# A change to a kernel

A Trainium2 kernel in raw Bass for eight cores. Each change is traced through the code before it is run; then its result is given, and at the end why.

## The inputs

From the reference program:

~~~python
D_MODEL = 1024
BATCH = 8
SEQ = 2048
DEPTH = 1
DEC_BATCH = 128
DEC_SEQ = 4
PAST_LEN = 16384
PAGE_SIZE = 128
D_MIX = D_MODEL
HEAD_DIM = 64
D_ATTN = D_MIX // 2
N_HEADS = D_ATTN // HEAD_DIM
N_KV_HEADS = 2
N_REP = N_HEADS // N_KV_HEADS
D_KV = N_KV_HEADS * HEAD_DIM
D_SSM = D_MIX - D_ATTN
SSM_GROUP = 16
N_SSM_GROUPS = D_SSM // SSM_GROUP
SSM_STATE = 64
WINDOW = 128
BLOCK = WINDOW
NUM_BUCKETS = 32
MAX_DISTANCE = 128
D_FF = 2816
D_IN = D_ATTN + 2 * D_KV + D_SSM
RMS_EPS = 1e-6
NEG_INF = -1e30
DT_MIN = 0.001
DT_MAX = 0.1
kernel_name = 'hymba_swa_sink_s5_macaron_step'
def setup_inputs(seed: int = 0) -> dict:
    key = jax.random.key(seed)
    ks = iter(jax.random.split(key, 40))
    f32 = jnp.float32
    def nrm(shape, scale):
        return jax.random.normal(next(ks), shape, f32) * scale
    w_buf = min(WINDOW, PAST_LEN)
    L, G, P, C = DEPTH, N_SSM_GROUPS, SSM_STATE, SSM_GROUP
    inp = {}
    inp['x_prompt'] = nrm((BATCH, SEQ, D_MODEL), 1.0)
    inp['x_sample'] = nrm((DEC_BATCH, DEC_SEQ, D_MODEL), 1.0)
    inp['cache_k'] = nrm((L, DEC_BATCH, w_buf, N_KV_HEADS, HEAD_DIM), 1.0)
    inp['cache_v'] = nrm((L, DEC_BATCH, w_buf, N_KV_HEADS, HEAD_DIM), 1.0)
    inp['state_ssm_re'] = nrm((L, DEC_BATCH, G, P), 0.3)
    inp['state_ssm_im'] = nrm((L, DEC_BATCH, G, P), 0.3)
    inp['rel_bias'] = nrm((NUM_BUCKETS, N_HEADS), 0.5)
    inp['ffn1_norm'] = 1.0 + nrm((L, D_MODEL), 0.01)
    inp['ffn1_w_gate'] = nrm((L, D_MODEL, D_FF), D_MODEL ** -0.5)
    inp['ffn1_w_up'] = nrm((L, D_MODEL, D_FF), D_MODEL ** -0.5)
    inp['ffn1_w_down'] = nrm((L, D_FF, D_MODEL), D_FF ** -0.5)
    inp['mix_norm'] = 1.0 + nrm((L, D_MODEL), 0.01)
    inp['w_in'] = nrm((L, D_MODEL, D_IN), D_MODEL ** -0.5)
    inp['sinks'] = nrm((L, N_HEADS), 0.5)
    inp['log_dt'] = jax.random.uniform(next(ks), (L, G), f32, math.log(DT_MIN), math.log(DT_MAX))
    inp['a_re'] = -0.5 + nrm((L, G, P), 0.01)
    inp['a_im'] = math.pi * jnp.arange(P, dtype=f32) + nrm((L, G, P), 0.01)
    inp['b_re'] = nrm((L, G, P, C), (2.0 * C) ** -0.5)
    inp['b_im'] = nrm((L, G, P, C), (2.0 * C) ** -0.5)
    inp['c_re'] = nrm((L, G, C, P), (2.0 * P) ** -0.5)
    inp['c_im'] = nrm((L, G, C, P), (2.0 * P) ** -0.5)
    inp['d_skip'] = nrm((L, D_SSM), 0.5)
    inp['w_glu'] = nrm((L, D_SSM, D_SSM), D_SSM ** -0.5)
    inp['b_glu'] = nrm((L, D_SSM), 0.01)
    inp['w_out'] = nrm((L, D_MIX, D_MODEL), D_MIX ** -0.5)
    inp['ffn2_norm'] = 1.0 + nrm((L, D_MODEL), 0.01)
    inp['ffn2_w_gate'] = nrm((L, D_MODEL, D_FF), D_MODEL ** -0.5)
    inp['ffn2_w_up'] = nrm((L, D_MODEL, D_FF), D_MODEL ** -0.5)
    inp['ffn2_w_down'] = nrm((L, D_FF, D_MODEL), D_FF ** -0.5)
    inp['final_norm'] = 1.0 + nrm((D_MODEL,), 0.01)
    return inp
~~~

## The kernel

This version passes the check below. Parts that the changes do not touch are left out, as marked.

~~~python
import contextlib
import numpy as np
import concourse.bass as bass
import concourse.mybir as mybir
from concourse.ap import AP as _AP
from concourse.bass_utils import run_bass_kernel_spmd
F32 = mybir.dt.float32
BF16 = mybir.dt.bfloat16
I32 = mybir.dt.int32
AF = mybir.ActivationFunctionType
ALU = mybir.AluOpType
NCORES = 8
D = 1024
KC = 8
DFF = 2816
NJ = 22
NJH = 11
# ... lines 18 to 21 left out
BLK_TILE = [0, 0, 0, 0, 1, 1, 1, 1, 2, 2, 2, 3, 3, 3, 4, 4, 4]
HALF = [[0, 1], [2, 3, 4]]
HBASE = [0, 1024]
HLEN = [1024, 1088]
HN = 256
# ... lines 27 to 63 left out
    def add(self, name, step):
        sig = Sig(self.es.enter_context(self.nc.semaphore("s_" + name)), step)
        self.every.append(sig)
        return sig
    def dma(self, name):
        if name not in self.dmas:
            self.dmas[name] = self.add("d_" + name, 16)
        return self.dmas[name]
# ... lines 72 to 75 left out
    def matmul(self, *a, **k):
        return self
# ... lines 78 to 84 left out
    def wait_ge(self, sig, key):
        if self.counting:
            return
        v = sig.at[key]
        if self.upto.get(sig, 0) < v:
            self.upto[sig] = v
            self.e.wait_ge(sig.sem, v)
    def after(self, toks):
        for sig, key in toks:
            self.wait_ge(sig, key)
# ... lines 95 to 100 left out
    def pump(self, us, cap=1e9):
        if self.done:
            return
        self.credit = min(self.credit + us * self.rate, cap)
        while self.credit > 0:
            try:
                c = next(self.gen)
            except StopIteration:
                self.done = True
                return
            if c is None:
                self.credit = min(self.credit, 0.0)
                return
            self.credit -= c
# ... lines 115 to 119 left out
class Mem:
# ... lines 121 to 168 left out
        self.ud = self.nc.dram_tensor("scr_u", [2, 4, 4, 32, 4, 272], BF16).ap()
        self.tabd = self.nc.dram_tensor("scr_tab", [8, 128, 2, 2, HN], F32).ap()
    def alloc(self):
# ... lines 172 to 174 left out
        self.hB = sb("hB_s", [128, KC * 1088], BF16)
# ... lines 176 to 180 left out
        self.BzU = self.BzR[:].rearrange("p a b r g q -> p (a b r g q)").rearrange("p (k l r n) -> p k l r n", k=4, l=4, r=2)
        self.ux = sb("ux_s", [128, 4, HN], BF16)
# ... lines 183 to 187 left out
        self.x0 = sb("x0_s", [128, 16, 2, 16], F32)
# ... lines 189 to 197 left out
        self.BT = sb("BT_s", [128, 2, 8, 128], BF16)
        self.ident = sb("ident_s", [128, 128], BF16)
        self.ones1 = sb("ones1_s", [128, 64], BF16)
        self.BTsc = sb("BTsc_s", [128, 2, 16, 4, 4], BF16)
        self.BTsn = sb("BTsn_s", [128, 4, 64], BF16)
        self.ES = sb("ES_s", [128, 4], F32)
# ... lines 204 to 210 left out
        self.ps = [self.es.enter_context(nc.psum_tensor("ps%d" % i, [128, 512], F32))[:] for i in range(6)]
# ... lines 212 to 215 left out
        self.sg = [self.sgt[:, 0:512], self.sgt[:, 512:1024]]
        self.pT = [self.sgt[:, 256 * i:256 * i + 256].bitcast(BF16) for i in range(4)]
        self.rt = [self.rtt[:, 0:512], self.rtt[:, 512:1024]]
# ... lines 219 to 224 left out
        self.kT = m[:, 9792:11904]
        self.vtok = m[:, 11904:14080].rearrange("p (b n) -> p b n", n=128)
        self.hf = [self.hA[:, :], self.hB[:, :]]
        self.h3 = [self.hA[:, :].rearrange("p (k t) -> p k t", k=KC), self.hB[:, :].rearrange("p (k t) -> p k t", k=KC)]
        self.a3 = self.aT[:, :].rearrange("p (j t) -> p j t", j=NJH)
# ... lines 230 to 237 left out
        for half in range(2):
# ... lines 239 to 244 left out
            self.Xb.append([v2(w[:, 5120 + 520 * i:5120 + 520 * i + 520]) for i in range(5)] + [v2(self.xbx[:, :])])
            self.gt.append(w[:, 0:4096].bitcast(F32).rearrange("p (o n) -> p o n", o=4))
            self.wo_own.append([w[:, (7 - c) * HLEN[half]:(7 - c) * HLEN[half] + 1024] for c in range(2)])
        wB = self.hB[:, 5640:7688].bitcast(F32)
        self.sq4 = [wB[:, 256 * i:256 * i + 256].rearrange("p (a b) -> p a b", a=16) for i in range(4)]
        self.uxs = self.hB[:, 7720:7976].rearrange("p (k l b) -> p k l b", k=4, l=4)
        self.cKT = self.hB[:, 4096:6144].rearrange("p (b n) -> p b n", n=128)
        self.cV = self.hB[:, 6144:8192].rearrange("p (b n) -> p b n", n=128)
        S = self.hB[:, :].bitcast(F32)
        self.jota = S[:, 0:256].bitcast(I32)
# ... lines 255 to 297 left out
    def xpart(self, ap, ti, k0, nk, o=0, n=None):
# ... lines 299 to 301 left out
    def xs(self, kc, ti, o=0, n=None):
# ... lines 303 to 315 left out
def xtok(S, st, kc, ti, o=0):
# ... lines 317 to 319 left out
def sqtok(S, gi, kc, ti, o=0):
    return (S.sqd if gi == 0 and ti < 2 and kc % 2 else S.sqa), (gi, kc, ti, o)
class Plan:
    def __init__(self, S, pace):
        self.S = S
        self.pace = pace
        self.steps = []
        self.bank = [[] for _ in range(8)]
        self.sg = [[], []]
        self.rt = [[], []]
        self.hfree = [[], []]
# ... lines 331 to 334 left out
        for f, half in ((0, 0), (0, 1), (1, 0), (1, 1)):
# ... lines 336 to 343 left out
        self.slot_no = 0
        self.ycount = 0
        self.mixed_end = None
        self.h_done = None
# ... lines 348 to 354 stand in the diff
    def wload(self, after=()):
        if self.nxt < len(self.items):
# ... lines 357 to 359 left out
            self.add('wload', m, ('ring', i), self.items[m], list(self.ring[i]) + list(after))
# ... lines 361 to 375 left out
    def load_x(self, ti, k0, nk, after=()):
        self.add('x', ti, k0, nk, list(after))
        return self.S.dma("x%d%d" % (ti, k0)), 0
    def square(self, gi, kc, ti, eng='act', o=0, n=None):
# ... lines 380 to 384 left out
        for _ in self.norm_fin(gi, ti, bank):
            pass
    def norm_fin(self, gi, ti, bank, o=0, n=None):
        S = self.S
        n = TT[ti][1] if n is None else n
        rb = (ti + (o > 0)) % 2
        self.add('ms', gi, ti, bank, o, n, rb, self.bank[bank], self.rt[rb])
        self.bank[bank] = [(S.ln, (gi, ti, o))]
# ... lines 393 to 398 left out
        for ti in HALF[1]:
# ... lines 400 to 402 left out
        for i, ti in enumerate(HALF[1]):
            yield from self.norm_fin(0, ti, 6 + i % 2)
    def final_gen(self, half):
        for i, ti in enumerate(HALF[half]):
            yield None
            yield from self.final_tile(ti, 6 + i % 2)
    def final_tile(self, ti, bank, o=0, n=None):
# ... lines 410 to 417 left out
    def ffn(self, f, half, pre=None, last=False):
        S = self.S
# ... lines 420 to 484 left out
    def down(self, f, half, h, c, ti, wt, b, o=0, n=None):
        n = TT[ti][1] if n is None else n
        st = 1 + h + 3 * f
        key = (st, c, ti, o)
        self.add('down', key, (f, half, h), wt, b, n, self.bank[b])
        self.bank[b] = [(self.S.res, key)]
# ... lines 491 to 494 left out
        for k, (ti, o, n) in enumerate(((2, 0, 384), (3, 0, 384), (4, 0, 192), (4, 192, 128))):
# ... lines 496 to 512 left out
        S = self.S
# ... lines 514 to 532 left out
        for st, h, us in self.ffn(0, 0, pre={1: lambda: self.norm_now(0, 1, 7)}):
# ... lines 534 to 553 left out
        for st, h, us in self.ffn(1, 1, last=True):
# ... lines 555 to 561 left out
    def mixed(self, half, main):
        inp = Stream(self.inproj(half), 2.5)
        ssm = Stream(self.ssm(half), 0.85)
        att = Stream(self.attention(half), 1.0)
# ... lines 566 to 569 left out
        self.no_y = False
        for st, h, us in main:
            self.slot_no += 1
            if (st, h) != stage:
# ... lines 574 to 579 left out
                elif stage == ('d', 0):
                    att.drain()
# ... lines 582 to 590 left out
            if stage == ('g', 0):
                if not inp.done:
                    if n == 10:
                        inp.drain()
# ... lines 595 to 602 stand in the diff
                ssm.rate = 0.4
                ssm.pump(us, cap=3.0)
                ssm.rate = 0.85
            elif stage == ('g', 1):
                ssm.pump(us, cap=4.0)
            else:
                if us > 1.0:
# ... lines 610 to 612 left out
        S = self.S
# ... lines 614 to 627 left out
        S = self.S
# ... lines 629 to 636 left out
        self.hfree[1] = [(S.dma('tabo%d' % i), it) for i, it in ((0, 6), (1, 7), (2, 5))]
        self.tabs_out = list(self.hfree[1])
    def inproj(self, half):
        S = self.S
# ... lines 641 to 647 left out
        gs = []
        for i, ti in enumerate(tiles[:2]):
# ... lines 650 to 653 left out
        for _ in gs[0]:
# ... lines 655 to 669 left out
        for i, ti in enumerate(tiles):
            if i == 1:
                for g in gs[1:]:
                    for _ in g:
                        pass
                bk = [4, 5, 6, 7]
            for kt in range(4):
                t_last = group('u', kt, ti, S.uev)
                if ti == tiles[-1]:
                    self.add('u_out', half, kt)
                yield 1.75 * TT[ti][1] / 512.0
        for i in range(2):
            self.add('win', half, 'q%d' % (2 + i), [t_last])
        for ti in tiles:
            group('k', 0, ti, S.kev)
            yield 1.75 * TT[ti][1] / 512.0
        for blk in (range(8) if half == 0 else range(8, 17)):
            b = bk[cnt % len(bk)]
            cnt += 1
            self.add('vproj', half, blk, b, self.bank[b])
            self.bank[b] = [(S.kvo, blk) if blk >= 15 else (S.vev, blk)]
# ... lines 691 to 696 left out
        self.hfree[half] = [t_last]
        if half == 1:
# ... lines 699 to 741 stand in the diff
            self.step_post()
    def step_post(self):
        for g in list(self.post):
# ... lines 745 to 748 left out
    def tick(self):
        if self.slot_no != self.post_slot:
            self.post_slot = self.slot_no
            self.step_post()
# ... lines 753 to 759 stand in the diff
            for i in range(1, 5):
                xb[i] = xb[i] + [(S.supd, 1)]
        self.add('tab', half, 0, tab[0] + self.tabs_out)
# ... lines 763 to 778 stand in the diff
            for pl in range(4):
                xb[(4 * kt + pl) % 6] = [(S.y, (half, kt, 'x'))]
            yield from self.gelu(half, kt)
        def chain(pr):
            b = pr % 2
            self.add('chain', half, pr, 0, free)
# ... lines 785 to 797 left out
            if pr + 2 < 16:
                self.add('tab', half, pr + 2, [(S.ssm, (half, pr, 'c'))] + self.tabs_out)
            yield 0.72
            self.add('chain', half, pr, 7, xb[pr % 6])
# ... lines 802 to 831 stand in the diff
                while self.no_y:
                    yield None
                    self.tick()
                self.post.append(y_gen(pr // 4))
                self.post_slot = self.slot_no
        while self.post:
            yield None
            self.tick()
# ... lines 840 to 845 left out
    def gelu(self, half, kt):
        S = self.S
        self.add('gelu', half, kt, 0, self.rt[0] + self.rt[1])
# ... lines 849 to 853 left out
        self.bank[6] = self.bank[7] = [(S.gel, (half, kt))]
        self.rt = [[(S.gel, (half, kt))], [(S.gel, (half, kt))]]
    def ssm_sample(self):
        S = self.S
        free = list(self.hfree[1])
# ... lines 859 to 864 stand in the diff
        self.add('s_add')
        self.bank[6] = [(S.supd, 1)]
        yield
        for kt in range(4):
            self.add('s_y', kt, self.bank[7], self.rt[0])
            yield
        self.add('s_gelu', 0)
        yield
        self.add('s_gelu', 1)
        self.bank[7] = [(S.sgel, 3)]
        self.rt[0] = [(S.sgel, 3)]
    def mix_tail(self, half):
        S = self.S
        tiles = HALF[half]
        if half == 1:
# ... lines 880 to 885 left out
        for ti in tiles:
# ... lines 887 to 895 left out
        self.hfree[half] = gfree + self.hfree[half] + ([(S.satt, 0)] if half == 1 else [])
# ... lines 897 to 925 left out
        for i, ti in enumerate(tiles):
# ... lines 927 to 935 left out
        S = self.S
# ... lines 937 to 951 left out
        self.sg = [[(S.ssv, 0)], [(S.ssv, 0)]]
        self.bank[5] = [(S.sden, 0)]
        yield None
        self.add('s_att')
        self.rt[0] = [(S.satt, 0)]
        self.bank[4] = [(S.satt, 0)]
        yield None
class Program:
# ... lines 960 to 963 left out
        self.S = Signals(self.nc, self.es)
# ... lines 965 to 989 left out
    def tensor(self, en):
        S, m, e = self.S, self.m, en.e
        ps = m.ps
        for step in self.plan.steps:
# ... lines 994 to 1020 left out
            elif kind == 'down':
# ... lines 1022 to 1026 left out
                for jj in range(NJH):
                    en.wait_ge(S.prod, (f, half, h, jj, ti))
                    mm = e.matmul(ps[b][:, :n], w3[:, jj, :], m.as_(jj, ti)[:, o:o + n], start=jj == 0, stop=jj == NJH - 1)
                mm.then_inc(*S.down(key))
            elif kind == 'proj':
# ... lines 1032 to 1037 left out
                for kc in range(KC):
                    en.wait_ge(S.row, (1, ti, kc, 0))
                    mm = e.matmul(ps[b][:, :n], w[:, kc, :], m.hs(kc, ti), start=kc == 0, stop=kc == KC - 1)
                mm.then_inc(*S.proj(key))
            elif kind == 'vproj':
                half, blk, b, had = a
                n = 128 if blk < 16 else 64
                c0 = 0 if blk >= 15 else 128
                l0 = blk * 128 - HBASE[half]
                en.wait_ge(S.dma("win%dkv" % half), 0)
                en.after(had)
                for kc in range(KC):
                    en.wait_ge(S.row, (1, BLK_TILE[blk], kc, 0))
# ... lines 1051 to 1099 stand in the diff
                for ti in HALF[half]:
                    en.wait_ge(S.uev, (half, 'u', kt, ti))
                en.wait_ge(S.ssm, (half, 4 * kt + 3, 'l'))
                en.after(had)
                for l in range(4):
                    for r in range(2):
                        for pl in range(4):
                            pr = 4 * kt + pl
                            mm = e.matmul(m.psY[32 * pl:32 * pl + 32, l, :], m.CpR[:, pr, l, r, :], m.Xb[half][pr % 6][:, r, 0:HN],
                                          start=l % 2 == 0 and r == 0, stop=False, skip_group_check=True)
                mm.then_inc(*S.y((half, kt, 'x')))
                for l in range(4):
                    for s in range(l + 1):
                        mm = e.matmul(m.psY[:, l, :], m.Kin[:, kt, l - s, :], m.uS[kt][:, s, 0:HN], start=False, stop=s == l, skip_group_check=True)
                mm.then_inc(*S.y((half, kt, 'y')))
            elif kind == 's_z':
                had, = a
                en.wait_ge(S.dma('bzi'), (3, 3))
                en.wait_ge(S.dma('uxs'), (3, 3))
                en.after(had)
                for kt in range(4):
                    for pl in range(4):
                        for r in range(2):
                            o = 128 * kt + 32 * pl + 16 * r
                            mm = e.matmul(ps[6][:, o:o + 16], m.BzU[:, kt, pl, r, :], m.uxs[:, kt, pl, :],
# ... lines 1125 to 1166 left out
            elif kind == 's_pv':
# ... lines 1168 to 1173 left out
                for g in range(2):
# ... lines 1175 to 1179 left out
                    mm = e.matmul(ps[5][gs, 0:256], m.ones1[:, :], m.pT[g][:, 0:256], start=False, stop=True)
                mm.then_inc(*S.ssv(0))
            elif kind == 'glu':
                half, ti, had, _ = a
# ... lines 1184 to 1188 left out
                for oc in range(4):
                    en.after(had[oc])
                    for kt in range(4):
                        mm = e.matmul(ps[4 + oc][:, :n], m.wglu[:, kt, oc * 128:(oc + 1) * 128], m.yS[kt][:, l0:l0 + n], start=kt == 0, stop=kt == 3)
                    mm.then_inc(*S.glu((half, ti, oc)))
            elif kind == 'outp':
                key, half, (buf, t_w), b, had = a
                _, c, ti, _ = key
                l0, n = TT[ti][0] - HBASE[half], TT[ti][1]
                w = m.wo_own[half][buf[1]] if buf[0] == 'own' else m.wm[:, 1024 * buf[1]:1024 * buf[1] + 1024]
                w3 = w.rearrange("p (k n) -> p k n", k=8)
                en.wait_ge(*t_w)
# ... lines 1201 to 1207 stand in the diff
                    if i == 4:
                        en.wait_ge(S.gated, (half, ti, 3))
                    rhs = m.q[:, i, l0:l0 + n] if i < 4 else m.yS[i - 4][:, l0:l0 + n]
                    mm = e.matmul(ps[b][:, :n], w3[:, i, :], rhs, start=i == 0, stop=i == 7)
                mm.then_inc(*S.outp(key))
            elif kind == 'setup':
# ... lines 1214 to 1218 left out
                elif label in ('kin_pe0', 'kin_pe1', 'kin_pe2', 'kin_pe3'):
# ... lines 1220 to 1223 left out
                    for tau in range(4):
                        for r in range(2):
                            for pl in range(4):
                                mm = e.matmul(kp[32 * pl:32 * pl + 32, 4 * kt + tau, :], m.BLm[:, 4 * kt + pl, tau, r, :, :].rearrange("p g c -> p (g c)"),
                                              m.C0m[:, 4 * kt + pl, r, :, :].rearrange("p g c -> p (g c)"), start=r == 0, stop=r == 1)
                    mm.then_inc(*S.kin(kt))
    def scalar(self, en):
        S, m, e = self.S, self.m, en.e
        ps = m.ps
        for step in self.plan.steps:
# ... lines 1234 to 1244 left out
            elif kind == 'ms':
# ... lines 1246 to 1251 left out
                e.activation(out=rt[:, :n], in_=rt[:, :n], func=AF.Exp, scale=-0.5).then_inc(*S.rstd((gi, ti, o)))
            elif kind == 'pair':
                for key, s, _, _, _, sg_had in a[0]:
# ... lines 1255 to 1257 left out
                    e.activation(out=m.sg[s % 2][:, :n], in_=ps[GATE_BANK[s]][:, :n], func=AF.Silu).then_inc(*S.silu(key))
            elif kind == 'proj':
                key, b, _ = a
# ... lines 1261 to 1267 left out
                elif what == 'q':
                    en.wait_ge(S.proj, key)
                    e.activation(out=m.q[:, i, l0:l0 + n], in_=ps[b][:, :n], func=AF.Copy, scale=0.125).then_inc(*S.qev(key))
            elif kind == 'vproj':
                half, blk, b, _ = a
                if blk >= 15:
                    n = 128 if blk < 16 else 64
                    ko = m.kvbuf[:, 256 * (blk - 15):256 * (blk - 15) + 256]
                    en.wait_ge(S.vproj, blk)
# ... lines 1277 to 1293 stand in the diff
                    en.wait_ge(S.y, (half, kt, 'y'))
                    en.after(rt_had)
                    e.activation(out=m.G, in_=m.psY, func=AF.Square).then_inc(*S.gsq((half, kt)))
                elif i == 1:
                    en.wait_ge(S.gpoly, (half, kt))
                    e.activation(out=m.G, in_=m.G, func=AF.Tanh, scale=GELU_S).then_inc(*S.gtanh((half, kt)))
            elif kind == 's_y':
                kt, _, rt_had = a
# ... lines 1302 to 1306 left out
            elif kind == 's_gelu':
                if a[0] == 0:
                    en.wait_ge(S.sgpoly, 0)
                    e.activation(out=m.rtt[:, 0:256], in_=m.rtt[:, 0:256], func=AF.Tanh, scale=GELU_S).then_inc(*S.sgtanh(0))
            elif kind == 's_sc':
                _, sg_had = a
                for g in range(2):
                    en.wait_ge(S.ssc, ('c', g))
                    en.after(sg_had)
                    e.activation(out=m.pT[g][:, 0:256], in_=ps[4 + g][:, 0:256], func=AF.Exp).then_inc(*S.ssx(('c', g)))
# ... lines 1317 to 1386 left out
    def vector(self, en):
        S, m, e = self.S, self.m, en.e
        ps = m.ps
        mul, add, sub = ALU.mult, ALU.add, ALU.subtract
        setup = self.setup_dve(en)
        for step in self.plan.steps:
# ... lines 1393 to 1421 left out
            elif kind == 'down':
                key, _, _, b, n, _ = a
# ... lines 1424 to 1428 left out
            elif kind == 'outp':
                key, _, _, b, _ = a
                _, c, ti, _ = key
# ... lines 1432 to 1436 left out
            elif kind == 'proj':
                key, b, _ = a
                half, what, i, ti = key
                if what == 'k':
                    t0, n = TT[ti]
                    en.wait_ge(S.proj, key)
                    e.tensor_copy(out=m.kT[:, t0:t0 + n], in_=ps[b][:, :n]).then_inc(*S.kev(key))
            elif kind == 'vproj':
                half, blk, b, _ = a
                n = 128 if blk < 16 else 64
# ... lines 1447 to 1461 stand in the diff
                for i in range(6):
                    e.memset(m.Xb[0][i][:, :, 0:1], 0.0).then_inc(*S.xz(i))
            elif kind == 'chain':
# ... lines 1465 to 1467 left out
                C = m.tab[half][b][:, 0, :].unsqueeze(1).to_broadcast([128, 2, HN])
# ... lines 1469 to 1471 left out
                if i == 0:
# ... lines 1473 to 1475 left out
                    if pr > 0:
                        en.wait_ge(S.ssm, (half, pr - 1, 'l'))
                    e.tensor_tensor(out=P, in0=zb, in1=C, op=mul).then_inc(*S.ssm((half, pr, 'p')))
                elif i == 1:
                    en.wait_ge(S.ssm, (half, pr, 'p'))
                    e.tensor_tensor(out=Q, in0=zb, in1=T, op=mul).then_inc(*S.ssm((half, pr, 'q')))
                elif i == 2:
                    en.wait_ge(S.ssm, (half, pr, 'q'))
                    e.tensor_tensor(out=P[:, 0, :], in0=P[:, 0, :], in1=Q[:, 1, :], op=add).then_inc(*S.ssm((half, pr, 'a')))
                    e.tensor_tensor(out=P[:, 1, :], in0=P[:, 1, :], in1=Q[:, 0, :], op=sub).then_inc(*S.ssm((half, pr, 'b')))
# ... lines 1486 to 1510 left out
            elif kind == 'turned':
# ... lines 1512 to 1516 left out
                for r, (c, s, op) in enumerate(((tc, ts, sub), (ts, tc, add))):
# ... lines 1518 to 1523 left out
                    e.tensor_tensor(out=m.stI[:, r, :], in0=q0, in1=q1, op=op).then_inc(*S.turned(3 * r + 2))
            elif kind == 'gelu':
                half, kt, i, _ = a
# ... lines 1527 to 1536 left out
            elif kind == 's_rot':
                free, = a
                en.wait_ge(S.dma('ssm_in'), 15)
                e.tensor_copy(out=m.XbS[:], in_=m.x0[:]).then_inc(*S.sxb(0))
                q = m.sq4
                x0r, x0i = m.x0[:, :, 0, :], m.x0[:, :, 1, :]
                L4r = m.L4[:, 0, :].unsqueeze(2).to_broadcast([128, 16, 16])
                L4i = m.L4[:, 1, :].unsqueeze(2).to_broadcast([128, 16, 16])
                en.after(free)
                e.tensor_tensor(out=q[0], in0=x0r, in1=L4r, op=mul).then_inc(*S.sst(0))
                e.tensor_tensor(out=q[1], in0=x0i, in1=L4i, op=mul).then_inc(*S.sst(1))
                e.tensor_tensor(out=q[2], in0=x0i, in1=L4r, op=mul).then_inc(*S.sst(2))
                e.tensor_tensor(out=q[3], in0=x0r, in1=L4i, op=mul).then_inc(*S.sst(3))
            elif kind == 's_add':
                q = m.sq4
                en.wait_ge(S.sst, 3)
                e.tensor_tensor(out=q[0], in0=q[0], in1=q[1], op=sub).then_inc(*S.sst(4))
                e.tensor_tensor(out=q[2], in0=q[2], in1=q[3], op=add).then_inc(*S.sst(5))
                en.wait_ge(S.sst, 5)
                en.wait_ge(S.sxb, 0)
                en.wait_ge(S.sz, 0)
                zv = ps[6].rearrange("p (a r b) -> p a r b", a=16, r=2)
                e.tensor_tensor(out=m.x0[:, :, 0, :], in0=zv[:, :, 0, :], in1=q[0], op=add).then_inc(*S.supd(0))
                e.tensor_tensor(out=m.x0[:, :, 1, :], in0=zv[:, :, 1, :], in1=q[2], op=add).then_inc(*S.supd(1))
            elif kind == 's_gelu':
                g = m.rtt[:, 0:256]
                if a[0] == 0:
                    en.wait_ge(S.sgsq, 0)
                    e.scalar_tensor_tensor(out=g, in0=g, scalar=GELU_K, in1=ps[7][:, 0:256], op0=add, op1=mul).then_inc(*S.sgpoly(0))
# ... lines 1566 to 1577 left out
            elif kind == 's_pv':
                rt_had = a[2]
# ... lines 1580 to 1583 left out
                e.tensor_tensor(out=v4(m.rt[0][:, 0:256]), in0=v4(ps[5][:, 0:256]),
                                in1=m.ES[:].unsqueeze(1).unsqueeze(3).to_broadcast([128, 16, 4, 4]), op=add).then_inc(*S.sden(0))
# ... lines 1586 to 1598 left out
        S, m, e = self.S, self.m, en.e
        mul, add, sub = ALU.mult, ALU.add, ALU.subtract
        at = [0]
        def done(ins, key=None):
# ... lines 1603 to 1605 left out
        last = [(S.dma('ssm_in'), 15)]
        def chained():
            en.wait_ge(*last[0])
        def tt(o, x, y, op, key=None):
# ... lines 1610 to 1617 left out
        def stt(o, x, s, y, op0, op1, key=None):
            chained()
            done(e.scalar_tensor_tensor(out=o, in0=x, scalar=s, in1=y, op0=op0, op1=op1), key)
        def cp(o, x, key=None):
            chained()
            done(e.tensor_copy(out=o, in_=x), key)
        def fill(o, v, key=None):
            chained()
            done(e.memset(o, v), key)
        def cmul(o_r, o_i, a_r, a_i, b_r, b_i, t1, t2, c, first=None):
# ... lines 1628 to 1823 left out
        for kt in range(4):
# ... lines 1825 to 1828 left out
        for kt in range(4):
            stt(m.KPd[:, kt, :], m.eye, m.dsk[:, kt:kt + 1], kp[:, 4 * kt, :], mul, add)
            yield None, c
        for pl in range(4):
# ... lines 1833 to 1838 left out
        S, m, e = self.S, self.m, en.e
# ... lines 1840 to 1895 left out
    def sync(self, en):
        S, m, e = self.S, self.m, en.e
        d = m.dram
        outs = []
        for step in self.plan.steps:
# ... lines 1901 to 1918 left out
            elif kind == 'setup':
# ... lines 1920 to 1922 left out
                elif a[0] == 'kin_pe0':
                    en.wait_ge(S.dma('bzo'), 0)
                    for s in range(4):
                        for pl in range(4):
                            e.dma_start(out=m.BzU[32 * s:32 * s + 32, :, pl].rearrange("p k r n -> p k (r n)"),
                                        in_=m.bzd[pl, :, :, s, :]).then_inc(*S.dma('bzi')((s, pl)))
# ... lines 1929 to 1946 left out
            elif kind == 'u_out':
                half, kt = a
                n = HLEN[half] // 4
                for ti in HALF[half]:
# ... lines 1951 to 1961 stand in the diff
                for kt in range(4):
                    en.wait_ge(S.dma('uo%d' % kt), 1)
                    for s in range(4):
                        e.dma_start(out=m.uxs[32 * s:32 * s + 32, kt],
                                    in_=m.ud[1, kt, :, :, s, HN:HN + 16].rearrange("l c b -> c l b")).then_inc(*S.dma('uxs')((kt, s)))
# ... lines 1967 to 1970 left out
            elif kind == 'kv_out':
# ... lines 1972 to 1976 left out
                for b in range(16):
                    e.dma_start(out=d["ks"][b, 124:128, :], in_=kv[4 * b:4 * b + 4, 256:384]).then_inc(*S.dma('kvo')(2 + 2 * b))
                    e.dma_start(out=d["vs"][b, 124:128, :], in_=kv[4 * b:4 * b + 4, 384:512]).then_inc(*S.dma('kvo')(3 + 2 * b))
                outs.append((S.dma('kvo'), 33))
            elif kind == 's_add':
                en.wait_ge(S.supd, 1)
                e.dma_start(out=d["st_s"], in_=m.x0[:]).then_inc(*S.dma('st_s')(0))
                outs.append((S.dma('st_s'), 0))
            elif kind == 'st_out':
                en.wait_ge(S.ssm, (1, 15, 'l'))
# ... lines 1987 to 2069 left out
        x0 = np.stack([sre[16 * c:16 * c + 16], sim[16 * c:16 * c + 16]], 0)
# ... lines 2071 to 2104 left out
~~~

## The check

Each version is built for the chip and then run in the instruction-level simulator with its race detector on. The run must end, and the outputs must be finite and agree with the reference within bounds. A version can fail by a data race, a semaphore race, a deadlock, NaN or inf, wrong values, a read of memory that it has not written, or a refusal by the build. The simulator fills memory that was never written with NaN and refuses most reads of bytes that still belong to an earlier tile.

## Change 1, to the kernel above

~~~diff
--- before.py
+++ after.py
@@ -348,7 +348,7 @@
         self.a_done = None
         self.w_own = {}
         self.tabs_on = False
-        self.ux_had = []
+        self.ux_had = [[], []]
         self.main()
     def add(self, *step):
         self.steps.append(step)
@@ -595,8 +595,8 @@
                     else:
                         inp.pump(us)
                 else:
+                    ssm.pump(us)
                     next(samp, None)
-                    ssm.pump(us)
             elif stage == ('d', 0):
                 if us > 1.0:
                     att.pump(us)
@@ -699,43 +699,30 @@
             self.add('kv_out')
     def attention(self, half):
         S = self.S
-        pt = [list(self.sg[0]), list(self.sg[0]), list(self.sg[1]), list(self.sg[1])]
-        def scores(n, kb, ty, sl):
-            key = (n, kb)
-            self.add('score', half, n, kb, ty, sl, [self.bank[2], self.bank[3]], [pt[sl], pt[sl + 1]])
-            self.bank[2] = [(S.pexp, (n, kb, 0))]
-            self.bank[3] = [(S.pexp, (n, kb, 1))]
-            return key
-        def pv(n, kb, sl, first, last):
-            self.add('pv', n, kb, sl, first, last, self.bank[6], self.bank[7])
-            pt[sl] = pt[sl + 1] = [(S.pv, (n, kb))]
-        def finish(n):
-            rb = n % 2
-            self.add('att', half, n, rb, self.rt[rb])
-            self.bank[7] = [(S.den, n)]
-            self.rt[rb] = [(S.attn, n)]
-            self.bank[6] = [(S.attn, n)]
+        pt = [list(self.sg[0]), list(self.sg[1])]
+        def scores(n, h):
+            self.add('score', half, n, h, [self.bank[2], self.bank[3]], pt[h])
+            self.bank[2] = [(S.pexp, (n, h, 0))]
+            self.bank[3] = [(S.pexp, (n, h, 1))]
+        def pv(n, h):
+            self.add('pv', n, h, self.bank[6 + h])
+            pt[h] = [(S.pv, (n, h))]
+        def finish(n, h):
+            self.add('att', half, n, h, self.rt[h])
+            self.bank[6 + h] = self.rt[h] = [(S.attn, (n, h))]
         prev = None
         for n in range(8 * half, 8 * half + 8):
-            if n > 0:
-                scores(n, n - 1, 1, 0)
+            for h in range(2):
                 if prev is not None:
-                    pv(prev, prev, 2, prev == 0, True)
-                    finish(prev)
-                    prev = None
+                    pv(*prev)
+                scores(n, h)
+                if prev is not None:
+                    finish(*prev)
+                prev = n, h
                 yield None
-                scores(n, n, 0, 2)
-                pv(n, n - 1, 0, True, False)
-                prev = n
-                yield None
-            else:
-                scores(n, n, 0, 2)
-                prev = n
-                yield None
-        pv(prev, prev, 2, False, True)
-        finish(prev)
-        for i in range(2):
-            self.sg[i] = pt[2 * i] + pt[2 * i + 1]
+        pv(*prev)
+        finish(*prev)
+        self.sg = [list(pt[0]), list(pt[1])]
         yield 0.0
     def flush_post(self):
         while self.post:
@@ -753,7 +740,8 @@
     def ssm(self, half):
         S = self.S
         free = list(self.hfree[half])
-        self.add('u_in', half, 0, self.ux_had)
+        for j in range(2):
+            self.add('u_in', half, 0, j, self.ux_had[j])
         tab = [list(free), list(free)]
         xb = [list(free) for _ in range(6)]
         if half == 1:
@@ -763,16 +751,16 @@
         self.add('tab', half, 1, tab[1] + self.tabs_out)
         if half == 0:
             self.add('x_zero', free)
-        z_done = set()
-        def emit_z(k):
-            kt = k // 2
-            pls = (2 * (k % 2), 2 * (k % 2) + 1)
-            self.add('z', half, kt, pls, [self.bank[4 + pl % 2] for pl in pls])
-            z_done.update(4 * kt + pl for pl in pls)
-            if k % 2:
-                self.ux_had = [(S.z, (half, 4 * kt + 3))]
-                if kt < 3:
-                    self.add('u_in', half, kt + 1, self.ux_had)
+        z_next = 0
+        def emit_z():
+            nonlocal z_next
+            pr = z_next
+            z_next += 1
+            self.add('z', half, pr, self.bank[4 + pr % 2])
+            if pr % 2:
+                self.ux_had[pr // 2 % 2] = [(S.z, (half, pr))]
+                if pr + 3 < 16:
+                    self.add('u_in', half, pr // 4 + 1, pr // 2 % 2, self.ux_had[pr // 2 % 2])
         def y_gen(kt):
             yield
             self.add('y', half, kt, self.bank[6] + self.bank[7])
@@ -802,30 +790,30 @@
             yield 0.85
             self.add('chain', half, pr, 8, ())
             yield 0.3
-        emit_z(0)
+        emit_z()
+        emit_z()
         yield None
         self.add('wglu', half, self.wm[0] + self.wm[1])
-        zk, zslot = 1, None
+        zslot = None
         for pr in range(16):
-            if pr % 2 == 0 and pr > 0:
-                while pr not in z_done:
-                    if zslot is not None and self.slot_no > zslot:
-                        emit_z(zk)
-                        zk, zslot = zk + 1, None
-                        break
-                    yield None
-                    self.tick()
+            while z_next <= pr:
+                if zslot is not None and self.slot_no > zslot:
+                    emit_z()
+                    zslot = None
+                    break
+                yield None
+                self.tick()
             i = 0
             while xb_block(pr, self.ycount - 4 * half):
                 yield None
                 self.tick()
             for c in chain(pr):
                 i += 1
-                if pr % 2 == 1 and i == 2 and zk < 8:
+                if i == 4 and pr + 2 < 16:
                     zslot = self.slot_no
                 if zslot is not None and self.slot_no > zslot:
-                    emit_z(zk)
-                    zk, zslot = zk + 1, None
+                    emit_z()
+                    zslot = None
                 yield c
                 self.tick()
             if pr % 4 == 3:
@@ -859,6 +847,8 @@
         self.add('us_in', free)
         yield
         self.add('s_rot', free)
+        yield
+        yield
         yield
         self.add('s_z', self.bank[6])
         yield
@@ -1051,49 +1041,55 @@
                     mm = e.matmul(ps[b][0:n, c0:256], m.h3[half][:, kc, l0:l0 + n], m.wkv[:, kc, c0:256], start=kc == 0, stop=kc == KC - 1)
                 mm.then_inc(*S.vproj(blk))
             elif kind == 'score':
-                half, n, kb, ty, sl, had, _ = a
-                q0 = n * 128 - HBASE[half]
+                half, n, h, had, _ = a
+                q0 = n * 128 + 64 * h - HBASE[half]
                 ti = BLK_TILE[n]
+                nk = 512 if n else 256
                 en.wait_ge(S.dma('id'), 0)
                 en.wait_ge(S.setd, 'tables')
                 for g in range(2):
                     en.after(had[g])
-                    e.matmul(ps[2 + g], m.ident[:], m.BT[:, ty, 4 * g:4 * g + 4, :], start=True, stop=False)
+                    for c in (slice(0, 64), slice(64, 128)):
+                        e.matmul(ps[2 + g][c, 0:nk], m.ident[:, c], m.BT[:, 0:nk // 256, 4 * g:4 * g + 4, 64 * h:64 * h + 64],
+                                 start=True, stop=False, skip_group_check=True)
                 for r in range(4):
                     en.wait_ge(S.qev, (half, 'q', r, ti))
-                en.wait_ge(S.kev, (half, 'k', 0, ti))
-                en.wait_ge(S.kev, (half if kb >= 8 * half else 0, 'k', 0, BLK_TILE[kb]))
-                for g in range(2):
-                    gs = slice(64 * g, 64 * g + 64)
-                    e.matmul(ps[2 + g], m.kT[gs, kb * 128:(kb + 1) * 128], m.q[gs, :, q0:q0 + 128],
-                             start=False, stop=True).then_inc(*S.score((n, kb, g)))
+                for kb in (n - 1, n) if n else (0,):
+                    en.wait_ge(S.kev, (half if kb >= 8 * half else 0, 'k', 0, BLK_TILE[kb]))
+                    c0 = 256 * (n - kb)
+                    for g in range(2):
+                        gs = slice(64 * g, 64 * g + 64)
+                        mm = e.matmul(ps[2 + g][:, c0:c0 + 256], m.kT[gs, kb * 128:(kb + 1) * 128], m.q[gs, :, q0:q0 + 64],
+                                      start=False, stop=True, skip_group_check=True)
+                        if kb == n:
+                            mm.then_inc(*S.score((n, h, g)))
             elif kind == 'pv':
-                n, kb, sl, first, last, o_had, d_had = a
-                if first:
-                    en.after(o_had)
-                en.wait_ge(S.vev, kb)
-                for g in range(2):
-                    gs = slice(64 * g, 64 * g + 64)
-                    en.wait_ge(S.pexp, (n, kb, g))
-                    e.matmul(ps[6][gs, :], m.vtok[:, kb, gs], m.pT[sl + g], start=first, stop=last)
-                if first:
-                    en.after(d_had)
+                n, h, had = a
+                en.after(had)
                 en.wait_ge(S.setd, 'ones1')
                 for g in range(2):
-                    gs = slice(64 * g, 64 * g + 64)
-                    mm = e.matmul(ps[7][gs, :], m.ones1[:, :], m.pT[sl + g], start=first, stop=last)
-                mm.then_inc(*S.pv((n, kb)))
+                    en.wait_ge(S.pexp, (n, h, g))
+                kbs = (n - 1, n) if n else (0,)
+                for kb in kbs:
+                    en.wait_ge(S.vev, kb)
+                for den in range(2):
+                    for kb in kbs:
+                        c0 = 256 * (n - kb)
+                        for g in range(2):
+                            gs = slice(64 * g, 64 * g + 64)
+                            mm = e.matmul(ps[6 + h][gs, 256 * den:256 * den + 256], m.ones1[:, :] if den else m.vtok[:, kb, gs],
+                                          m.pT[2 * h + g][:, c0:c0 + 256], start=den == 0 and kb == kbs[0], stop=kb == n, skip_group_check=True)
+                mm.then_inc(*S.pv((n, h)))
             elif kind == 'z':
-                half, kt, pls, had = a
+                half, pr, had = a
+                kt, pl = pr // 4, pr % 4
                 en.wait_ge(S.dma('bzi'), (3, 3))
-                en.wait_ge(S.dma('ux'), (half, kt, 3))
-                for toks in had:
-                    en.after(toks)
-                for pl in pls:
-                    for r in range(2):
-                        mm = e.matmul(ps[4 + pl % 2][:, HN * r:HN * r + HN], m.BzU[:, kt, pl, r, :], m.ux[:, pl, 0:HN],
-                                      start=r == 0, stop=True, skip_group_check=True)
-                    mm.then_inc(*S.z((half, 4 * kt + pl)))
+                en.wait_ge(S.dma('ux%d' % (pl // 2)), (half, kt, 3))
+                en.after(had)
+                for r in range(2):
+                    mm = e.matmul(ps[4 + pr % 2][:, HN * r:HN * r + HN], m.BzU[:, kt, pl, r, :], m.ux[:, pl, 0:HN],
+                                  start=r == 0, stop=True, skip_group_check=True)
+                mm.then_inc(*S.z((half, pr)))
             elif kind == 'y':
                 half, kt, had = a
                 en.wait_ge(S.setd, 'kin')
@@ -1201,7 +1197,7 @@
                 en.after(had)
                 for blk in range(17):
                     if BLK_TILE[blk] == ti and blk < 16:
-                        en.wait_ge(S.attn, blk)
+                        en.wait_ge(S.attn, (blk, 1))
                     elif BLK_TILE[blk] == ti:
                         en.wait_ge(S.satt, 0)
                 for i in range(8):
@@ -1277,17 +1273,19 @@
                     en.wait_ge(S.vev, blk)
                     e.activation(out=ko[0:n, :], in_=ps[b][0:n, 0:256], func=AF.Copy).then_inc(*S.kvo(blk))
             elif kind == 'score':
-                half, n, kb, ty, sl, _, p_had = a
+                half, n, h, _, p_had = a
+                nk = 512 if n else 256
                 for g in range(2):
-                    en.wait_ge(S.score, (n, kb, g))
-                    en.after(p_had[g])
-                    e.activation(out=m.pT[sl + g], in_=ps[2 + g], func=AF.Exp).then_inc(*S.pexp((n, kb, g)))
+                    en.wait_ge(S.score, (n, h, g))
+                    en.after(p_had)
+                    e.activation(out=m.pT[2 * h + g][:, 0:nk], in_=ps[2 + g][:, 0:nk], func=AF.Exp).then_inc(*S.pexp((n, h, g)))
             elif kind == 'att':
-                half, n, rb, _ = a
-                en.wait_ge(S.den, n)
-                e.activation(out=m.rt[rb], in_=m.rt[rb], func=AF.Ln).then_inc(*S.lnd(n))
-                en.wait_ge(S.lnd, n)
-                e.activation(out=m.rt[rb], in_=m.rt[rb], func=AF.Exp, scale=-1.0).then_inc(*S.rden(n))
+                half, n, h, _ = a
+                rt = m.rt[h][:, 0:256]
+                en.wait_ge(S.den, (n, h))
+                e.activation(out=rt, in_=rt, func=AF.Ln).then_inc(*S.lnd((n, h)))
+                en.wait_ge(S.lnd, (n, h))
+                e.activation(out=rt, in_=rt, func=AF.Exp, scale=-1.0).then_inc(*S.rden((n, h)))
             elif kind == 'gelu':
                 half, kt, i, rt_had = a
                 if i == 0:
@@ -1447,15 +1445,16 @@
                 en.wait_ge(S.vproj, blk)
                 e.tensor_copy(out=m.vtok[0:n, blk, :], in_=ps[b][0:n, 128:256]).then_inc(*S.vev(blk))
             elif kind == 'att':
-                half, n, rb, rt_had = a
-                q0 = n * 128 - HBASE[half]
+                half, n, h, rt_had = a
+                q0 = n * 128 + 64 * h - HBASE[half]
                 v = lambda ap: ap.rearrange("p (r q) -> p r q", r=4)
-                en.wait_ge(S.pv, (n, n))
+                rt = m.rt[h][:, 0:256]
+                en.wait_ge(S.pv, (n, h))
                 en.wait_ge(S.setd, 'es')
                 en.after(rt_had)
-                e.tensor_tensor(out=v(m.rt[rb]), in0=v(ps[7]), in1=m.ES[:].unsqueeze(2).to_broadcast([128, 4, 128]), op=add).then_inc(*S.den(n))
-                en.wait_ge(S.rden, n)
-                e.tensor_tensor(out=m.q[:, :, q0:q0 + 128], in0=v(ps[6]), in1=v(m.rt[rb]), op=mul).then_inc(*S.attn(n))
+                e.tensor_tensor(out=v(rt), in0=v(ps[6 + h][:, 256:512]), in1=m.ES[:].unsqueeze(2).to_broadcast([128, 4, 64]), op=add).then_inc(*S.den((n, h)))
+                en.wait_ge(S.rden, (n, h))
+                e.tensor_tensor(out=m.q[:, :, q0:q0 + 64], in0=v(ps[6 + h][:, 0:256]), in1=v(rt), op=mul).then_inc(*S.attn((n, h)))
             elif kind == 'x_zero':
                 free, = a
                 en.after(free)
@@ -1951,11 +1950,12 @@
                     en.wait_ge(S.uev, (half, 'u', kt, ti))
                 e.dma_start(out=m.ud[half, kt, :, :, :, 0:n].rearrange("l c s n -> (l c) s n"), in_=m.uS[kt][:, :, 0:n]).then_inc(*S.dma('uo%d' % kt)(half))
             elif kind == 'u_in':
-                half, kt, had = a
+                half, kt, j, had = a
                 en.wait_ge(S.dma('uo%d' % kt), half)
                 en.after(had)
                 for s in range(4):
-                    e.dma_start(out=m.ux[32 * s:32 * s + 32, :, 0:HN], in_=m.ud[half, kt, :, :, s, 0:HN].rearrange("l c n -> c l n")).then_inc(*S.dma('ux')((half, kt, s)))
+                    e.dma_start(out=m.ux[32 * s:32 * s + 32, 2 * j:2 * j + 2], in_=m.ud[half, kt, 2 * j:2 * j + 2, :, s, 0:HN].rearrange("l c n -> c l n")
+                                ).then_inc(*S.dma('ux%d' % j)((half, kt, s)))
             elif kind == 'us_in':
                 had, = a
                 en.after(had)
~~~

### Trace

1. Hunks in order.
- `ux_had` becomes two lists.
- In `mixed`, `ssm.pump(us)` moves ahead of `next(samp, None)`.
- `attention` is recut into (n, h) units of 64 queries. Scores use banks 2/3, PV uses bank 6+h, probabilities use `pT[2h+g]`, denominators use `rt[h]`.
- `ssm` issues `u_in` in halves j, and `z` one pair at a time through `z_next`.
- `ssm_sample` gains two `yield`s after `s_rot`.
- Tensor, scalar and vector code follow the (n, h) keys; `outp` waits `(blk, 1)`.
- Sync `u_in` uses semaphores `d_ux0` and `d_ux1`.

2. Score layout. For n=0, `nk`=256, kb=0 and c0=0. For n=9, h=1, kb=8 goes to columns 256:512 and kb=9 to 0:256. The bias reads `BT[:, 0:2, ...]`, so type 0 lands on 0:256 (diagonal) and type 1 on 256:512 (previous block), as `scores(n, n-1, 1, 0)` had it. The free size is 2·4·64=512 fp32, one bank. The two `start=True` matmuls write partitions 0:64 and 64:128. The Trainium skill's PSUM page clears per bank × quadrants written, so neither clears the other. The later `start=False` products find every bit set and add. This is right.

3. Does PV lose a partial sum in its shared bank? `start=den == 0 and kb == kbs[0]` is true once per g, and g=0 and g=1 write different quadrants. The denominator columns 256:512 then have clear bits, so kb=n-1 overwrites and kb=n adds. For n=0 one matmul does each. The accumulation holds.

4. Reuse in attention. `pv(n,h)` waits `bank[6+h]`, which is `attn(n-1,h)`. The exponent into `pT[2h+g]` waits `pt[h]`, the earlier `pv` of the same h. `attn` overwrites `q[:, :, q0:q0+64]` after `S.pv`, which follows that unit's only score reads; the other h uses other columns. `ES` broadcasts to [128,4,64], matching both 256-column views. `outp` waits `(blk, 1)`, after `(blk, 0)` on the same DVE counter. No race appears here.

5. `u_in`: odd pr=1,3,5,7,9,11 load (kt,j)=(1,0),(1,1),(2,0),(2,1),(3,0),(3,1); pr=13 and 15 load nothing. Each reload waits `z(pr)`, the last reader of its half. Four DMAs of 16 per load finish before the next load on that semaphore, because `z` waited key `(half, kt, 3)`. Half 1 starts from `ux_had` set at pr=13 and 15. The sources `uo%d` are issued in `inproj`, and the branch that pumps `ssm` runs once `inp.done`.

6. `z`: pr=0 and 1 go out at once, and each chain pr≤13 arms one more at i==4. Could one arming overwrite a pending one? That needs a whole chain inside one slot. The full chain cost and `us` are partly left out, so this is possible only for a very large slot. If it happened, the loop at pr=15 would spin with `zslot` None. It stays a small residual risk.

7. Now the moved pump and the added yields, half 1. What depends on the sample path? `sq4` lies in `hB` 5640:7688. `Xb[1][i]` is `w[5120+520*i ...]`: i=1 is 5640:6160 and i=4 is 7200:7720. Hence `xb[i] = xb[i] + [(S.supd, 1)]` for i=1..4, passed to `self.add('chain', half, pr, 7, xb[pr % 6])`. `supd(1)` is incremented by the DVE in `s_add`. The `chain` steps are handled in `vector`, and their `S.ssm` increments come from there; the step 7 lines themselves are left out.

8. The DVE runs the step list in order. So chain(1, step 7) must stand after `s_add` in `plan.steps`, or the DVE waits for its own later instruction. Is that order kept?
Before: visible calls of `next(samp)` give call 1 `us_in`, call 2 `s_rot`, call 3 `s_z`, call 4 `s_add`, each ahead of that slot's pump.
After: call 1 `us_in`, call 2 `s_rot`, calls 3 and 4 nothing, call 5 `s_z`, call 6 `s_add`, now behind the sixth pump. The margin shrinks by nearly three pumps.

9. How far does `ssm` get in six pumps? Pump 1 emits z0 and z1 and stops at `yield None`. Pumps 2 to 6 run chains at rate 0.85. Chain costs seen are 0.72, 0.85 and 0.3; nine steps of that size make roughly 6 µs, and steps 0 to 6 roughly 5. So chain(1, 7) is emitted after about 11 µs of credit. A gate/up unit on a 512-column tile is 16 matmuls of about 216 ns, near 3.5 µs, giving about 3 µs of credit per slot. Pumps 2 to 5 give about 12, so chain(1, 7) falls in pump 5. With two tiles per slot it falls earlier still. `s_add` comes after pump 6.

10. Does anything hold chain 1 back? `while z_next <= pr` passes at pr=1, since z0 and z1 were both issued at the start. Arming of later z does not block chain 1. `xb_block` is left out, but its second argument counts finished y groups, which suggests slot reuse from pr=6 on. `tick` only steps `post`, which is empty. No printed line stops it. Lines 582 to 590 are left out and could advance the sample path.

11. Consequence: the DVE reaches chain(1, 7), waits for `supd` at the value `s_add` gives, and `s_add` stands behind it on the same queue. `wait_ge` takes its value from the key table, so the wait is emitted without complaint. PE, ACT and the outputs then stop.

12. Weighing. The attention recut and the split `ux` loads close; their riskiest access, the shared PV bank, is closed by `start=den == 0 and kb == kbs[0]`. The sample reorder is the likely fault: a self-wait on the DVE on every schedule if the slot estimates hold. The uncertainty lies in the unseen slot lengths. The forecast is a deadlock.

Verdict before the run: it deadlocks (chance of passing: 42 in 100).

### Result

The version deadlocked.

~~~text
DeadlockException: Deadlock detected!
simulate(): machine quiescent with 5 timeline(s) still parked — deadlock:
  Core 0: DVE waits for an instruction of its own.
  Core 0: DVE is stuck at I-13205 (EventSemaphore, just before kernel.py:1499): s_supd (Sem138) is 0 and must be >= 2. DVE I-13230 (TensorTensor, kernel.py:1558) would add 1, but comes 25 instructions after this wait, on the same engine; 1 more instruction would add to it.
  Core 0: ACT is stuck at I-10765 (EventSemaphore, just before kernel.py:1254): s_prod (Sem110) is 123 and must be >= 124. DVE I-13210 (TensorTensor, kernel.py:1419) would add 1, but comes 5 instructions after I-13205, where DVE is stuck; 96 more instructions would add to it.
  Core 0: SP is stuck at I-303 (EventSemaphore, just before kernel.py:1983): s_supd (Sem138) is 0 and must be >= 2. DVE I-13230 (TensorTensor, kernel.py:1558) would add 1, but comes 25 instructions after I-13205, where DVE is stuck; 1 more instruction would add to it.
  Core 0: PE is stuck at I-5846 (EventSemaphore, just before kernel.py:1008): s_prod (Sem110) is 123 and must be >= 124. DVE I-13210 (TensorTensor, kernel.py:1419) would add 1, but comes 5 instructions after I-13205, where DVE is stuck; 96 more instructions would add to it.
  Core 0: PL is stuck at I-650 (EventSemaphore, just before kernel.py:1847): s_up (Sem108) is 125 and must be >= 126. PE I-5854 (Matmult, kernel.py:1008) would add 1, but comes 8 instructions after I-5846, where PE is stuck; 94 more instructions would add to it.
~~~

## Trying a fix

Steps 7 to 11 found it. `s_supd` is 0 and needs 2 at I-13205, the wait of `chain`; I-13230 of `s_add` stands 25 instructions later on the DVE. The two `yield`s added after `s_rot` set it off; removing them moves `s_add` ahead by two slots.

~~~diff
--- before.py
+++ after.py
@@ -849,6 +849,4 @@
         self.add('s_rot', free)
         yield
-        yield
-        yield
         self.add('s_z', self.bank[6])
         yield
~~~

`s_add` now follows the fourth pump instead of the sixth. I-13210, a product of the main stream, lies between the stuck wait and `s_add`, and only 25 instructions span them, so about one slot was missing and two are regained. The pump order and the recuts stay. The margin is likely one slot; a `chain` reaching step 7 in pump four would still deadlock, and later races may have been hidden. Chance of passing: 84 in 100.

The patched version passed the check.

The run confirms that `s_add` now precedes the guarded chain steps in this plan; the patched version was not run on a chip. It cures the fault, keeps `ssm.pump(us)` first and gives up the two added `yield`s, so less other work is listed between `s_rot` and `s_z`. The try's "about one slot was missing" does not follow from the visible calls. A product of the main stream stands between the wait and `s_add`, so the wait was listed in pump five at the latest, and the pass puts it after pump four. Removing one `yield` alone would then leave `s_add` behind pump five, after the wait, so both slots were needed and none is spare. This still rests on left-out lines of `mixed` and `chain`. No token enforces the order; a hold in `chain` before step 7 until `s_add` is listed would.

## Why change 1 failed

A wait on an in-order engine for an increment of that same engine can end only if the increment stands earlier in its queue. In this kernel the DVE's queue has the order of the plan, by `for step in self.plan.steps` in `vector`. Before the change, the fourth visible sample call listed `s_add` ahead of that slot's pump; pacing kept the order, and no token did. A chip would hang too: the Trainium skill's PSUM page calls the VectorE queue strict FIFO.

The trace in hindsight. The forecast was right, by the real cause. Steps 7 to 9 decided it: the `supd` guard, its DVE producer, and the sample path falling behind the pump. Step 8's "nearly three pumps" is exactly three by its own count: `s_add` stood behind three pumps before and behind six after. The patched version puts it behind four and passed.

Step 9 rested on guesses: the slot length, the chain costs ahead of the printed `yield 0.72`, `0.85` and `0.3`, and the pump in which chain 1 reaches step 7. The message gives the order, not that pump. Steps 6, 7 and 10 leaned on left-out lines: chain cost, the step 7 code, `xb_block` and the unseen part of `mixed`. The result settles that nothing there held chain 1 back long enough. Step 6's lost arming is ruled out for these two plans only: it would have left the loop at pr=15 spinning while the plan was made, and both versions reached the simulator.

To carry over. When emission order between two generators feeding one in-order queue is changed, list every token that one consumes and the other produces on the same engine, and count calls to confirm that the producer is still emitted first.
